# A change to a kernel

A Trainium2 kernel in Tile. Each change is traced through the code before it is run; then its result is given, and at the end why.

## The inputs

From the reference program:

~~~python
D_MODEL = 1024
BATCH = 1
SEQ = 1024
DEPTH = 1
GRID_W = 64
CTX_LEN = 256
FF_HALF = 2816
F_GROUPS = 4
F_GROUP_DIM = 128
F_WIDTH = F_GROUPS * F_GROUP_DIM
M_HEADS = 4
M_HEAD_DIM = 256
M_WIDTH = M_HEADS * M_HEAD_DIM
CONV_K = 3
CHUNK = 128
N_ADA = 9
EPS = 1e-6
COL_F = 0
COL_Q = COL_F + F_WIDTH
COL_K = COL_Q + M_WIDTH
COL_V = COL_K + M_WIDTH
COL_O = COL_V + M_WIDTH
COL_GATES = COL_O + M_WIDTH
COL_BR = COL_GATES + 4 * M_HEADS
IN_WIDTH = COL_BR + 2 * D_MODEL
kernel_name = "hybrid_fourier_mlstm_dit_layer"
_drawn_inputs = setup_inputs
def setup_inputs(seed: int = 0) -> dict:
    key = jax.random.key(seed)
    ks = jax.random.split(key, 20)
    nrm = lambda k, shape, s: jax.random.normal(k, shape, jnp.float32) * s
    D = D_MODEL
    b_in = nrm(ks[10], (DEPTH, IN_WIDTH), 0.02)
    f_bias = jnp.linspace(3.0, 6.0, M_HEADS, dtype=jnp.float32)
    b_in = b_in.at[:, COL_GATES + M_HEADS:COL_GATES + 2 * M_HEADS].add(f_bias)
    b_in = b_in.at[:, COL_GATES + 3 * M_HEADS:COL_GATES + 4 * M_HEADS].add(f_bias)
    return {
        "x": nrm(ks[0], (BATCH, SEQ, D), 1.0),
        "c": nrm(ks[1], (BATCH, D), 1.0),
        "ctx": nrm(ks[2], (BATCH, CTX_LEN, D), 1.0),
        "c_ctx": nrm(ks[3], (D,), 1.0),
        "w_ada": nrm(ks[4], (DEPTH, D, N_ADA * D), D ** -0.5),
        "b_ada": nrm(ks[5], (DEPTH, N_ADA * D), 0.02),
        "norm_g": 1.0 + nrm(ks[6], (DEPTH, 6, D), 0.05),
        "w13_a": nrm(ks[7], (DEPTH, D, 2 * FF_HALF), D ** -0.5),
        "w2_a": nrm(ks[8], (DEPTH, FF_HALF, D), FF_HALF ** -0.5),
        "w_in": nrm(ks[9], (DEPTH, D, IN_WIDTH), D ** -0.5),
        "b_in": b_in,
        "conv_w": nrm(ks[11], (DEPTH, CONV_K, 2 * M_WIDTH), CONV_K ** -0.5),
        "conv_b": nrm(ks[12], (DEPTH, 2 * M_WIDTH), 0.02),
        "head_g": 1.0 + nrm(ks[13], (DEPTH, M_WIDTH), 0.05),
        "w_four": nrm(ks[14], (DEPTH, F_WIDTH, D), F_WIDTH ** -0.5),
        "w_mproj": nrm(ks[15], (DEPTH, M_WIDTH, D), M_WIDTH ** -0.5),
        "w_out": nrm(ks[16], (DEPTH, D, D), D ** -0.5),
        "w13_b": nrm(ks[17], (DEPTH, D, 2 * FF_HALF), D ** -0.5),
        "w2_b": nrm(ks[18], (DEPTH, FF_HALF, D), FF_HALF ** -0.5),
    }
def setup_inputs(seed=0):
    import zlib
    import numpy as np
    out = dict(_drawn_inputs(seed))
    spreads = {}
    factors = {'ctx': 3.633, 'conv_b': 8.0, 'head_g': 3.81}
    for name, (base, spread) in spreads.items():
        noise = np.random.default_rng([zlib.crc32(name.encode()), seed]).standard_normal(out[name].shape)
        drawn = base * np.exp(spread * noise) if base else spread * noise
        out[name] = __import__('jax').numpy.asarray(drawn.astype(out[name].dtype))
    for name, factor in factors.items():
        out[name] = (out[name] * factor).astype(out[name].dtype)
    return out
~~~

## The kernel

This version passes the check below. Parts that the changes do not touch are left out, as marked.

~~~python
import math
from collections import deque
from contextlib import ExitStack
import numpy as np
import concourse.bass as bass
import concourse.tile as tile
from concourse import mybir
F32 = mybir.dt.float32
F32R = mybir.dt.float32r
AF = mybir.ActivationFunctionType
ALU = mybir.AluOpType
P = 128
D = 1024
ND = D // P
SEQ = 1024
CTX = 256
TB = 512
NB = SEQ // TB
FF = 2816
NF = FF // P
HEADS = 4
DH = 256
NCH = SEQ // P
NCC = CTX // P
EPS = 1e-6
C_Q, C_K, C_V, C_O, C_G, C_BR = 512, 1536, 2560, 3584, 4608, 4624
SLOT = 514
NEG = -1.0e30
class Kernel:
    def __init__(self, tc, es, a, out):
        self.tc, self.nc, self.a, self.out = tc, tc.nc, a, out
        pool = lambda name, **kw: es.enter_context(tc.tile_pool(name=name, bufs=1, **kw))
        self.sb = pool("sb")
        self.ps = pool("ps", space=bass.MemoryType.PSUM)
        self.dr = pool("dr", space=bass.MemoryType.DRAM)
        self.n = 0
        self.bg = deque()
        self.ahead = deque()
        self.rate = 1.0
        self.credit = 0.0
    def tick(self, part):
        self.credit = min(self.credit + self.rate * part, 8.0)
        while self.bg and self.credit >= 1.0:
            try:
                next(self.bg[0])
                self.credit -= 1.0
            except StopIteration:
                self.bg.popleft()
    def drain(self):
        while self.bg:
            for _ in self.bg.popleft():
                pass
    def later(self, *gens, rate=1.0):
        self.bg.extend(gens)
        self.rate = rate
    def name(self, s):
        self.n += 1
        return f"{s}_{self.n}"
    def const(self, shape, name, dt=F32):
        return self.sb.tile(shape, dt, tag=name, name=name)
    SLOTS = {"u": 16, "g": 36, "st": 4, "m": 4, "o": 8, "t": 3, "b": 2, "rb": 2, "acc": 1, "ld": 2, "wa": 2}
    def slot(self, tag, dt=F32, shape=None):
        t = self.sb.tile([P, SLOT], dt, tag=tag, bufs=self.SLOTS[tag], name=self.name(tag))
        return t if shape is None else t[:, :shape]
    def s512(self, tag, dt=F32):
        return self.slot(tag, dt)[:, :TB]
    def mm(self):
        return self.ps.tile([P, TB], F32, tag="mm", bufs=4, name=self.name("mm"))
    def aux(self, tag="aux"):
        return self.ps.tile([P, TB], F32, tag=tag, bufs=2, name=self.name(tag))
    def gslot(self, f):
        return self.s512("g" if f < 18 else "st" if f < 20 else "m", F32R)
    def scratch(self, shape, name):
        return self.dr.tile(shape, F32, tag=name, name=name)
    def small(self, shape, name, bufs=2, dt=F32):
        return self.sb.tile(shape, dt, tag=name, bufs=bufs, name=self.name(name))
    def wload(self, srcs):
        raw = self.sb.tile([P, 1024], F32, tag="wr", bufs=3, name=self.name("wr"))
        a = srcs[0].shape[1]
        o = 0
        for x in srcs:
            b = x.shape[2]
            self.nc.sync.dma_start(raw[:, : a * sum(y.shape[2] for y in srcs)].rearrange(
                "p (a b) -> p a b", a=a)[:, :, o : o + b], x)
            o += b
        return raw
    def wunit(self, src):
        nc = self.nc
        srcs = src if isinstance(src, list) else [src]
        a = srcs[0].shape[1]
        bs = [x.shape[2] for x in srcs]
        raw = self.ahead.popleft() if self.ahead else self.wload(srcs)
        hi = self.sb.tile([P, 1024], F32R, tag="wh", bufs=3, name=self.name("wh"))
        lo = self.sb.tile([P, 1024], F32R, tag="wl", bufs=3, name=self.name("wl"))
        rv, hv, lv = (t[:, : a * sum(bs)].rearrange("p (a b) -> p a b", a=a) for t in (raw, hi, lo))
        nc.scalar.copy(hv, rv)
        nc.vector.tensor_tensor(lv, rv, hv.bitcast(F32), op=ALU.subtract)
        return hv, lv
    def split_act(self, hi, lo, src):
        self.nc.scalar.copy(hi, src)
        self.nc.vector.tensor_tensor(lo, src, hi.bitcast(F32), op=ALU.subtract)
    def mm3(self, out, st, mv, first, last):
        sh, sl = st
        mh, ml = mv
        mul = self.nc.tensor.matmul
        mul(out, sh, mh, start=first, stop=False)
        mul(out, sh, ml, start=False, stop=False)
        mul(out, sl, mh, start=False, stop=last)
    def setup(self):
        nc, a = self.nc, self.a
        self.ident = self.const([P, P], "ident")
# ... lines 112 to 121 left out
        nc.gpsimd.memset(self.mhalf, -0.5)
        def rows(parts, n, name, eng):
            t = self.s512("ld")
            r0 = 0
# ... lines 126 to 150 left out
        self.prm = rows(
            [flat(a["conv_w"][0]), a["conv_b"][0], a["head_g"][0], b[C_Q:C_V], b[C_O:C_G], b[C_BR:]],
            112, "cc", nc.gpsimd)
# ... lines 154 to 214 left out
    def ada_cols(self, row, streams, ch, hf):
        nc = self.nc
        pc = self.aux()
        for d in range(4):
            nc.tensor.transpose(pc[:, 2 * d : 2 * d + 2], row[:2, d * P : (d + 1) * P], self.ident[:2, :2])
        j = slice(ch * 8 + hf * 4, ch * 8 + hf * 4 + 4)
        pv = pc[:, :8].rearrange("p (d s) -> p d s", s=2)
        for s in streams:
            nc.vector.tensor_tensor(self.ada[s][:, j], pv[:, :, s], self.b_ada[:, j], op=ALU.add)
    def pre(self, s, i, halves=(0, 1)):
        nc = self.nc
        key = ("pre", s, i)
        if key not in self.sgl:
            self.sgl[key] = self.const([P, ND], f"pre{s}{i}")
        t = self.sgl[key]
        ada, g = self.ada[s], self.norm_g
        o, n = 4 * halves[0], 4 * len(halves)
        nc.vector.scalar_tensor_tensor(
            t[:, o : o + n], ada[:, (3 * i + 1) * 8 + o : (3 * i + 1) * 8 + o + n], 1.0,
            g[:, 2 * i * 8 + o : 2 * i * 8 + o + n], op0=ALU.add, op1=ALU.mult)
        return t, ada[:, 3 * i * 8 : 3 * i * 8 + 8]
    def post(self, s, i):
        nc = self.nc
        t = self.const([P, ND], f"post{s}{i}")
        nc.vector.scalar_tensor_tensor(
            t, self.ada[s][:, (3 * i + 2) * 8 : (3 * i + 3) * 8], 1.0 if i == 1 else 0.5,
            self.norm_g[:, (2 * i + 1) * 8 : (2 * i + 2) * 8], op0=ALU.mult, op1=ALU.mult)
        return t
    def rstd_of(self, ssq, n, width, name=None):
        nc = self.nc
        t = self.small([P, 16], "rs_t", bufs=4)
        nc.vector.tensor_scalar(t[:, :n], ssq, 1.0 / width, EPS, op0=ALU.mult, op1=ALU.add)
        r = self.const([P, n], name) if name else self.small([P, 16], "rs_r", bufs=4)[:, :n]
        nc.gpsimd.tensor_tensor(r, t[:, :n], self.mhalf[:, :n], op=ALU.pow)
        return r
    def rows_bcast(self, rstd, n):
        pt = self.aux()
        for j in range(n):
            self.nc.tensor.matmul(pt[:, j * P : (j + 1) * P], rstd[:, j : j + 1].to_broadcast([P, P]), self.ident,
                                  start=True, stop=True)
        return pt[:, : n * P]
    def sumsq(self, tiles, T, out, name=None):
        nc = self.nc
        acc = self.slot("acc")[:, :T]
        for d in range(ND):
            if d == 0:
                nc.scalar.activation(acc, tiles[d], AF.Square)
            else:
                sq = self.slot("b")[:, :T]
                nc.scalar.activation(sq, tiles[d], AF.Square)
                nc.vector.tensor_tensor(acc, acc, sq, op=ALU.add)
            yield
        n = T // P
        pt = self.aux()
        for j in range(n):
            nc.tensor.matmul(pt[:, j : j + 1], acc[:, j * P : (j + 1) * P], self.ones, start=True, stop=True)
        out.append(self.rstd_of(pt[:, :n], n, D, name))
    def load_x(self, src, T, name, out, keep=False):
        nc = self.nc
        n = T // P
        xT = self.scratch([D, T], f"xT_{name}")
        ssq = self.small([P, 16], "x_ssq")
        tiles = [self.slot("o")[:, :T] for _ in range(ND)] if keep else []
        for j0 in range(0, n, 2):
            xs = {}
            for j in range(2):
                for hf in range(2):
                    x = xs[j, hf] = self.s512("g" if keep else "o")
                    r = (j0 + j) * P
                    nc.sync.dma_start(x, src[r : r + P, hf * TB : (hf + 1) * TB])
                    junk = self.s512("b")
                    q = 2 * (j0 + j) + hf
                    nc.scalar.activation(junk, x, AF.Square, accum_out=ssq[:, q : q + 1])
                yield
            for d0 in range(0, ND, 2):
                pt = self.aux("qc" if d0 % 4 else "aux")
                for i in range(2):
                    for j in range(2):
                        o = i * 256 + j * P
                        c = ((d0 + i) % 4) * P
                        nc.tensor.transpose(pt[:, o : o + P], xs[j, d0 // 4][:, c : c + P], self.ident)
                pv = pt.rearrange("p (i t) -> p i t", i=2)
                tok = slice(j0 * P, (j0 + 2) * P)
                if keep:
                    for i in range(2):
                        nc.scalar.copy(tiles[d0 + i][:, tok], pv[:, i, :])
                else:
                    o = self.s512("o")
                    nc.scalar.copy(o, pt)
                    nc.gpsimd.dma_start(xT[d0 * P : (d0 + 2) * P, tok].rearrange("(i p) t -> p i t", p=P),
                                        o.rearrange("p (i t) -> p i t", i=2))
                yield
        tot = self.small([P, 16], "x_tot")
        sv = ssq[:, : 2 * n].rearrange("p (j h) -> p j h", h=2)
        nc.vector.tensor_tensor(tot[:, :n], sv[:, :, 0], sv[:, :, 1], op=ALU.add)
        out += [xT, self.rstd_of(tot[:, :n], n, D, f"rx_{name}"), tiles]
    def spill(self, scr, tiles):
        for d, t in enumerate(tiles):
            self.nc.sync.dma_start(scr[d * P : (d + 1) * P, :], t)
            yield
    def prenorm(self, tiles, rstd, T, s, i, u, stages=None):
        nc = self.nc
        hi, lo = u
        pt = self.rows_bcast(rstd[0], T // P)
        rb = self.slot("rb")[:, :T]
        nc.scalar.copy(rb, pt)
        if stages is None:
            sc, sh = self.pre(s, i)
        for d in range(ND):
            if stages is not None and d % 4 == 0:
                hf = next(stages)
                sc, sh = self.pre(s, i, (hf,))
# ... lines 327 to 333 left out
    def reload(self, scr, T, c0=0):
        def f(d):
            t = self.slot("ld")[:, :T]
            self.nc.gpsimd.dma_start(t, scr[d * P : (d + 1) * P, c0 : c0 + T])
            return t
        return f
    def new_u(self, tag="u"):
        hs = [self.s512(tag, F32R) for _ in range(ND)]
        ls = [self.s512(tag, F32R) for _ in range(ND)]
        return hs, ls
    def ffn_in(self, w13, uh, ul):
# ... lines 345 to 347 left out
        for f in range(NF):
            ab = []
            for col in (f * P, FF + f * P):
                ww = self.wunit(w[:, :, col : col + P])
                pt = self.mm()
                for k in range(ND):
                    self.tick(1 / 8)
                    self.mm3(pt, (ww[0][:, k, :], ww[1][:, k, :]), (uh[k], ul[k]), k == 0, k == ND - 1)
                ab.append(pt)
            sil = self.s512("t")
            nc.scalar.activation(sil, ab[0], AF.Silu)
            nc.vector.tensor_tensor(sil, ab[1], sil, op=ALU.mult)
            gh, gl = self.gslot(f), self.gslot(f)
            self.split_act(gh, gl, sil)
            g.append((gh, gl))
        return g
    def proj_out(self, w2, g):
# ... lines 365 to 367 left out
        for dp in range(ND // 2):
# ... lines 369 to 372 left out
                    k = k0 + kk
                    self.tick(1 / 4)
                    for j in range(2):
                        c = slice(j * P, (j + 1) * P)
                        self.mm3(pd[j], (wh[:, kk, c], wl[:, kk, c]), g[k], k == 0, k == nk - 1)
            for j in range(2):
                o = self.s512("o")
                self.nc.scalar.copy(o, pd[j])
                res.append(o)
        return res
    def gain(self, s, i):
        if ("post", s, i) not in self.sgl:
            self.sgl["post", s, i] = self.post(s, i)
        return self.sgl["post", s, i]
    def residual(self, o, T, s, i, base, scr=None, c0=0, r=None, name=None):
        nc = self.nc
        q = []
        yield from self.sumsq(o, T, q)
        sg = self.gain(s, i)
        pt = self.rows_bcast(q[0], T // P)
        rb = self.slot("rb")[:, :T]
        nc.scalar.copy(rb, pt)
        for d in range(ND):
            b = base(d)
            yield
            nc.vector.tensor_tensor(o[d], o[d], rb, op=ALU.mult)
            nc.vector.scalar_tensor_tensor(o[d], o[d], sg[:, d : d + 1], b, op0=ALU.mult, op1=ALU.add)
            if scr is not None:
                nc.gpsimd.dma_start(scr[d * P : (d + 1) * P, c0 : c0 + T], o[d])
        if r is not None:
            yield from self.sumsq(o, T, r, name)
    def ffn_ctx_in(self, w13, uh, ul):
        nc = self.nc
        w = w13.rearrange("(k p) c -> p k c", p=P)
        g = []
        for c in range(6):
            wid = 512 if c < 5 else 256
            if c < 5:
                halves = [[self.mm(), self.mm()], [self.mm(), self.mm()]]
            else:
                halves = [[self.mm(), self.mm()]]
            for k0 in range(0, ND, 2):
                cols = [h * FF + c * 512 for h in range(2)]
                wk = w[:, k0 : k0 + 2, :]
                if c < 5:
                    units = [wk[:, :, o : o + 512] for o in cols]
                else:
                    units = [[wk[:, :, o : o + 256] for o in cols]]
                for h, src in enumerate(units):
                    ww = self.wunit(src)
                    for kk in range(2):
                        k = k0 + kk
                        self.tick(1 / 2)
                        for tt in range(2):
                            s = slice(tt * P, (tt + 1) * P)
                            self.mm3(halves[h][tt], (uh[k][:, s], ul[k][:, s]), (ww[0][:, kk, :], ww[1][:, kk, :]),
                                     k == 0, k == ND - 1)
            gt = []
            for tt in range(2):
                pa = halves[0][tt][:, :wid]
                pb = halves[1][tt][:, :wid] if c < 5 else halves[0][tt][:, 256:512]
                sil = self.s512("t")
                nc.scalar.activation(sil[:, :wid], pa, AF.Silu)
                nc.vector.tensor_tensor(sil[:, :wid], pb, sil[:, :wid], op=ALU.mult)
                gt.append(sil)
            for f2 in range(wid // 256):
                pt = self.aux()
                for i in range(2):
                    for tt in range(2):
                        o = i * 256 + tt * P
                        s = (2 * f2 + i) * P
                        nc.tensor.transpose(pt[:, o : o + P], gt[tt][:, s : s + P], self.ident)
                tag = "uuuuggssmmw"[len(g) // 2]
                tag = {"u": "u", "g": "g", "s": "st", "m": "m", "w": "wa"}[tag]
                gh, gl = self.s512(tag, F32R), self.s512(tag, F32R)
                self.split_act(gh, gl, pt)
                for i in range(2):
                    g.append((gh[:, i * 256 : (i + 1) * 256], gl[:, i * 256 : (i + 1) * 256]))
        return g
    def ffn_ctx_out(self, w2, g):
        nc = self.nc
        w = w2.rearrange("(k p) c -> p k c", p=P)
        pd = [[self.mm(), self.mm()], [self.mm(), self.mm()]]
        for k in range(NF):
            wh, wl = self.wunit(w[:, k : k + 1, :])
            self.tick(1)
            for tt in range(2):
                s = slice(tt * P, (tt + 1) * P)
                for h in range(2):
                    c = slice(h * TB, (h + 1) * TB)
                    self.mm3(pd[tt][h], (g[k][0][:, s], g[k][1][:, s]), (wh[:, 0, c], wl[:, 0, c]),
                             k == 0, k == NF - 1)
        ssq = self.small([P, 16], "x_ssq")
        os = []
        for tt in range(2):
            for h in range(2):
                o = self.s512("o")
                nc.vector.tensor_copy(o, pd[tt][h])
                junk = self.s512("b")
                nc.scalar.activation(junk, o, AF.Square, accum_out=ssq[:, 2 * tt + h : 2 * tt + h + 1])
                os.append(o)
        return os, ssq
    def ctx_residual(self, os, ssq, base, scr, r):
        nc = self.nc
        tot = self.small([P, 16], "x_tot")
        sv = ssq[:, :4].rearrange("p (j h) -> p j h", h=2)
        nc.vector.tensor_tensor(tot[:, :2], sv[:, :, 0], sv[:, :, 1], op=ALU.add)
        rstd = self.rstd_of(tot[:, :2], 2, D)
        for tt in range(2):
            for h in range(2):
                nc.vector.tensor_scalar_mul(os[2 * tt + h], os[2 * tt + h], rstd[:, tt : tt + 1])
            yield
        sg = self.gain(1, 0)
        res = []
        for d in range(ND):
            pt = self.aux()
            for tt in range(2):
                c = (d % 4) * P
                nc.tensor.transpose(pt[:, tt * P : (tt + 1) * P], os[2 * tt + d // 4][:, c : c + P], self.ident)
            b = base(d)
            yield
            o = self.slot("o")[:, :CTX]
            nc.vector.scalar_tensor_tensor(o, pt[:, :CTX], sg[:, d : d + 1], b, op0=ALU.mult, op1=ALU.add)
            nc.gpsimd.dma_start(scr[d * P : (d + 1) * P, :], o)
            res.append(o)
        yield from self.sumsq(res, CTX, r, "rc1")
    def conv(self, xs, T, ct, out):
        nc = self.nc
        w = lambda i: self.cv[:, i, ct : ct + 1]
        t = self.slot("t")[:, :T]
        nc.vector.tensor_scalar(t, xs[:, 1 : T + 1], w(1), w(3), op0=ALU.mult, op1=ALU.add)
        nc.vector.scalar_tensor_tensor(t, xs[:, 0:T], w(0), t, op0=ALU.mult, op1=ALU.add)
        nc.vector.scalar_tensor_tensor(t, xs[:, 2 : T + 2], w(2), t, op0=ALU.mult, op1=ALU.add)
        th = self.slot("t")[:, :T]
        nc.scalar.activation(th, t, AF.Tanh, scale=1.0 if ct < 8 else 16.0)
        nc.vector.scalar_tensor_tensor(out, th, 1.0, t, op0=ALU.add, op1=ALU.mult)
    def tok_major(self, wcol, stat, ntt, sinks):
        w = self.a["w_in"][0].rearrange("(k p) c -> p k c", p=P)
        ps = [self.mm() for _ in range(ntt)]
        for k0 in range(0, ND, 2):
            ww = self.wunit(w[:, k0 : k0 + 2, wcol : wcol + 512])
            for kk in range(2):
                k = k0 + kk
                self.tick(1 / 2)
                for tt in range(ntt):
                    self.mm3(ps[tt], stat(k, tt), (ww[0][:, kk, :], ww[1][:, kk, :]), k == 0, k == ND - 1)
        for tt in range(ntt):
            sinks(tt, ps[tt])
    def bias_row(self, col, tag="rb"):
        t = self.s512(tag)
        self.nc.gpsimd.dma_start(t, self.a["b_in"][0][col : col + 512].unsqueeze(0).to_broadcast([P, 512]))
        return t
    def v_sink(self, v, nchunk, base, brow):
        nc = self.nc
        def sink(tt, pt):
            c = base + tt
            for i in range(2):
                t = v[i][c // 2][:, (c % 2) * 257 : (c % 2) * 257 + 257]
                nc.vector.tensor_tensor(t[:, :256], pt[:, i * 256 : (i + 1) * 256], brow[:, i * 256 : (i + 1) * 256],
                                        op=ALU.add)
                nc.gpsimd.memset(t[:, 256:257], 1.0)
        return sink
    def gate_weights(self):
        nc = self.nc
        raw = self.sb.tile([P, 1024], F32, tag="wr", bufs=3, name=self.name("wr"))
        hi = self.sb.tile([P, 1024], F32R, tag="wh", bufs=3, name=self.name("wh"))
        lo = self.sb.tile([P, 1024], F32R, tag="wl", bufs=3, name=self.name("wl"))
# ... lines 540 to 549 left out
    def gate_rows(self, psums, T, m0, full, nm):
        nc = self.nc
        R = 36
        n = T // P
        NC = n * len(psums)
# ... lines 555 to 562 left out
        for hb, ps in enumerate(psums):
# ... lines 564 to 606 left out
        mo = self.const([R, 1], f"mo_{nm}")
# ... lines 608 to 615 left out
        db = self.const([P, 8, NC], f"db_{nm}")
        nc.gpsimd.dma_start(db, ds.unsqueeze(0).to_broadcast([P, 8, NC]))
        nq = 4 if full else 1
        cols = self.const([P, nq, NC, 8], f"cols_{nm}")
        for hb, (b, r, cm, e) in enumerate(halves):
            v3 = lambda t: t.rearrange("p (c t) -> p c t", t=P)
            bc = lambda t: t[:, hb * n : (hb + 1) * n].unsqueeze(2).to_broadcast([R, n, P])
            qs = []
            wk = r
            nc.vector.tensor_tensor(v3(wk), v3(r), bc(ml), op=ALU.subtract)
            nc.scalar.activation(wk, wk, AF.Exp)
            qs.append(wk)
            if full:
                M = cm
# ... lines 630 to 635 left out
                qs += [e, b, M]
            for q, t in enumerate(qs):
                pt = self.aux()
                for j in range(n):
                    nc.tensor.transpose(pt[:, j * R : (j + 1) * R], t[:, j * P : (j + 1) * P], self.ident[:R, :R])
                pv = pt[:, : n * R].rearrange("p (c r) -> p c r", r=R)
                for i, c in enumerate((0, 32)):
                    nc.vector.tensor_copy(cols[:, q, hb * n : (hb + 1) * n, i * 4 : i * 4 + 4], pv[:, :, c : c + 4])
        return cols, rs, db, mo
    def state_keys(self, ktok, wk):
        kw = self.small([P, DH], "kw")
        self.nc.scalar.activation(kw, ktok, AF.Copy, scale=wk)
        return kw
    def state_step(self, kw, vaug, dec, C, new):
        nc = self.nc
        for i in range(2):
            pt = self.aux()
            nc.tensor.matmul(pt[:, :257], kw[:, i * P : (i + 1) * P], vaug, start=True, stop=True)
            s = slice(i * 257, (i + 1) * 257)
            if C is None:
                nc.vector.tensor_copy(new[:, s], pt[:, :257])
            else:
                nc.vector.scalar_tensor_tensor(new[:, s], C[:, s], dec, pt[:, :257], op0=ALU.mult, op1=ALU.add)
    def ctx_project(self, u):
        nc = self.nc
        uh, ul = u
        stat = lambda k, tt: (uh[k][:, tt * P : (tt + 1) * P], ul[k][:, tt * P : (tt + 1) * P])
        gw = self.gate_weights()
        pg = self.mm()
        for k in range(ND):
            self.mm3(pg[:100, :CTX], (gw[0][:, k, :], gw[1][:, k, :]), (uh[k], ul[k]), k == 0, k == ND - 1)
        gates = self.gate_rows([pg], CTX, None, False, "c")
        kt = [self.slot("u") for _ in range(HEADS)]
        va = [self.slot("o") for _ in range(HEADS)]
        for c in range(2):
            raw = [None, None]
            def sink(tt, pt):
                raw[tt] = self.s512("u")
                nc.scalar.copy(raw[tt], pt)
            self.tok_major(C_K + c * 512, stat, 2, sink)
            for f in range(4):
                ct = 4 * c + f
                pt = self.aux()
                for tt in range(2):
                    nc.tensor.transpose(pt[:, tt * P : (tt + 1) * P], raw[tt][:, f * P : (f + 1) * P], self.ident)
                xs = self.slot("wa")
                nc.gpsimd.memset(xs[:, 0:1], 0.0)
                nc.gpsimd.memset(xs[:, CTX + 1 : CTX + 2], 0.0)
                nc.scalar.activation(xs[:, 1 : CTX + 1], pt[:, :CTX], AF.Identity, bias=self.prm[:, 80 + ct : 81 + ct])
                kf = self.slot("ld")[:, :CTX]
                self.conv(xs, CTX, 8 + ct, kf)
                pt = self.aux()
                for tt in range(2):
                    nc.tensor.transpose(pt[:, tt * P : (tt + 1) * P], kf[:, tt * P : (tt + 1) * P], self.ident)
                h, i = ct // 2, ct % 2
                dst = kt[h][:, :512].rearrange("p (c d) -> p c d", c=2)[:, :, i * P : (i + 1) * P]
                nc.vector.tensor_copy(dst, pt[:, :256].rearrange("p (c d) -> p c d", c=2))
        for c in range(2):
            br = self.bias_row(C_V + c * 512)
            self.tok_major(C_V + c * 512, stat, 2, self.v_sink([[va[2 * c]], [va[2 * c + 1]]], 2, 0, br))
        cols, rs, db, mo = gates
        self.cst = self.scratch([HEADS * 2, P, SLOT], "cst")
        for h in range(HEADS):
            for d in range(2):
                C = None
                i = d * 4 + h
                for c in ((0, 1), (1, 0))[d]:
                    N = C if C is not None else self.slot("st")
                    kw = self.state_keys(kt[h][:, c * 256 : (c + 1) * 256], cols[:, 0, c, i : i + 1])
                    self.state_step(kw, va[h][:, c * 257 : (c + 1) * 257], db[:, i, c : c + 1], C, N)
                    C = N
                nc.gpsimd.dma_start(self.cst[h * 2 + d], C)
        self.m0 = mo
    def feat_major(self, col, u2, sink):
        w = self.a["w_in"][0].rearrange("(k p) c -> p k c", p=P)
        ww = self.wunit(w[:, :, col : col + P])
        ps = [self.mm() for _ in range(NB)]
        for b in range(NB):
            for k in range(ND):
                self.tick(1 / 16)
                self.mm3(ps[b], (ww[0][:, k, :], ww[1][:, k, :]), (u2[b][0][k], u2[b][1][k]), k == 0, k == ND - 1)
        sink(ps)
    def gate_proj(self, col, pc, scr, r, u2):
        nc = self.nc
        def sink(ps):
            for b in range(NB):
                t = self.s512("b")
                nc.scalar.activation(t, ps[b], AF.Tanh, bias=self.hp[:, pc : pc + 1], scale=0.5)
                nc.gpsimd.dma_start(scr[r * P : (r + 1) * P, b * TB : (b + 1) * TB], t)
        self.feat_major(col, u2, sink)
    def qk_proj(self, ct, u2):
        nc = self.nc
        outs = [self.s512("u") for _ in range(NB)]
        def sink(ps):
            xs = [self.slot("wa") for _ in range(NB)]
            bias = self.prm[:, 72 + ct : 73 + ct]
            ev = lambda o, i: nc.scalar.activation(o, i, AF.Identity, bias=bias)
            nc.gpsimd.memset(xs[0][:, 0:1], 0.0)
            nc.gpsimd.memset(xs[1][:, TB + 1 : TB + 2], 0.0)
            ev(xs[0][:, 1 : TB + 1], ps[0])
            ev(xs[1][:, 1 : TB + 1], ps[1])
            nc.vector.tensor_copy(xs[1][:, 0:1], xs[0][:, TB : TB + 1])
            nc.vector.tensor_copy(xs[0][:, TB + 1 : TB + 2], xs[1][:, 1:2])
            for b in range(NB):
                self.conv(xs[b], TB, ct, outs[b])
        self.feat_major(C_Q + ct * P, u2, sink)
        return outs
    def mlstm_head(self, h, q, k, v, gates):
        nc = self.nc
        cols, rs, db, _ = gates
        at = lambda t, i, c: t[i][c // 4][:, (c % 4) * P : (c % 4 + 1) * P]
        col = lambda qn, c, d: cols[:, qn, c, d * 4 + h : d * 4 + h + 1]
        col2 = lambda qn, c: cols[:, qn, c, :].rearrange("p (d h) -> p d h", d=2)[:, :, h]
        st = []
        for d in range(2):
            t = self.slot("st")
            nc.sync.dma_start(t, self.cst[h * 2 + d])
            st.append(t)
        ktok = [None] * 4
        kt = lambda c: ktok[c // 2][:, (c % 2) * 256 : (c % 2) * 256 + 256]
        va = lambda c: v[c // 2][:, (c % 2) * 257 : (c % 2) * 257 + 257]
        def tokens(c):
            if ktok[c // 2] is None:
                ktok[c // 2] = self.slot("g")
            pt = self.aux()
            for i in range(2):
                nc.tensor.transpose(pt[:, i * P : (i + 1) * P], at(k, i, c), self.ident)
            nc.scalar.copy(kt(c), pt[:, :256])
        Cf = st[0]
        Cb = {NCH - 1: st[1]}
        kw = {}
# ... lines 767 to 779 left out
        def weights(c):
            A, B = self.s512("m"), self.s512("m")
            W = A[:, :256].rearrange("p (d s) -> p d s", d=2)
            SW = A[:, 256:512].rearrange("p (d s) -> p d s", d=2)
# ... lines 784 to 789 left out
            S = self.aux()
# ... lines 791 to 818 left out
            work[c] = A, B, den
        def turn(c):
            A, B, den = work[c]
            pt = self.aux()
            nc.tensor.transpose(pt[:, :P], B[:, :P], self.ident)
            nc.scalar.copy(B[:, P : 2 * P], pt[:, :P])
        def values(c):
            A, B, den = work[c]
            hh = B[:, 256:512]
            pv = self.aux()
            nc.tensor.matmul(pv[:, :DH], B[:, P : 2 * P], va(c)[:, :DH], start=True, stop=True)
            nc.vector.tensor_tensor(hh, pv[:, :DH], hh, op=ALU.add)
            nc.scalar.activation(A[:, :DH], hh, AF.Square, accum_out=den[:, 10:11])
            rstd = self.rstd_of(den[:, 10:11], 1, DH)
            nc.vector.tensor_scalar_mul(hh, hh, rstd)
        def store(c):
            A, B, den = work.pop(c)
            hh = B[:, 256:512]
            pt = self.aux()
            for i in range(2):
                nc.tensor.transpose(pt[:, i * P : (i + 1) * P], hh[:, i * P : (i + 1) * P], self.ident)
            hT = B[:, :256].rearrange("p (i t) -> p i t", i=2)
            for i in range(2):
                j = 64 + 2 * h + i
                nc.scalar.activation(hT[:, i, :], pt[:, i * P : (i + 1) * P], AF.Copy, scale=self.hp[:, j : j + 1])
            dst = self.hn[h * DH : (h + 1) * DH, c * P : (c + 1) * P].rearrange("(i p) t -> p i t", p=P)
            nc.gpsimd.dma_start(dst, hT)
        while q[1] is None:
            yield
        kw[0] = self.state_keys(kt(0), col(0, 0, 0))
        for c in range(NCH + 1):
            if c < NCH:
                weights(c)
                yield
                turn(c)
            if c > 0:
                store(c - 1)
            yield
            if c < NCH:
                values(c)
                if c + 1 < NCH - 1:
                    kw[c + 1] = self.state_keys(kt(c + 1), col(0, c + 1, 0))
                yield
    def fourier_cols(self, u2):
        nc = self.nc
        kc = self.s512("m")
        nc.sync.dma_start(kc[:, :256], self.a["dft64"])
        self.z1 = [self.scratch([SEQ, 512], f"z1_{i}") for i in range(2)]
        br = self.bias_row(0, "st")
        for b in range(NB):
            def sink(tt, pt):
                z = self.s512("t")
                nc.vector.tensor_tensor(z, pt, br, op=ALU.add)
                for i in range(2):
                    po = self.aux()
                    nc.tensor.matmul(po, kc[:, i * P : (i + 1) * P], z, start=True, stop=True)
                    o = self.s512("t")
                    nc.scalar.copy(o, po)
                    r0 = b * TB + tt * P
                    nc.gpsimd.dma_start(self.z1[i][r0 : r0 + P, :], o)
            self.tok_major(0, lambda k, tt: (u2[b][0][k][:, tt * P : (tt + 1) * P], u2[b][1][k][:, tt * P : (tt + 1) * P]),
                           4, sink)
    def fourier_rest(self):
        nc = self.nc
        kr, kh = self.s512("rb"), self.s512("rb")
        nc.sync.dma_start(kr, self.a["dft16"])
        nc.sync.dma_start(kh[:, :256], self.a["dft128"])
        self.yf = self.scratch([4, P, 8, P], "yf")
        for j in range(8):
            zz = []
            for i in range(2):
                t = self.s512("ld")
                nc.sync.dma_start(t, self.z1[i].rearrange("(r c) h -> r c h", c=64)[:, j * 8 : (j + 1) * 8, :])
                zz.append(t)
            Y = [self.s512("acc"), self.s512("b")]
            for g2 in range(2):
                pt = self.mm()
                for gg in range(2):
                    g = 2 * g2 + gg
                    for i in range(2):
                        nc.tensor.matmul(pt[:, gg * 256 : (gg + 1) * 256], zz[i][:, g * P : (g + 1) * P],
                                         kr[:, i * 256 : (i + 1) * 256], start=i == 0, stop=i == 1)
                pv = pt.rearrange("p (g i t) -> p g i t", g=2, i=2)
                for i in range(2):
                    dst = Y[i].rearrange("p (g t) -> p g t", g=4)[:, 2 * g2 : 2 * g2 + 2, :]
                    (nc.scalar.copy if i else nc.vector.tensor_copy)(dst, pv[:, :, i, :])
            pt = self.mm()
            for i in range(2):
                nc.tensor.matmul(pt, kh[:, i * P : (i + 1) * P], Y[i], start=i == 0, stop=i == 1)
            o = self.s512("b")
            nc.scalar.copy(o, pt)
            nc.gpsimd.dma_start(self.yf[:, :, j, :].rearrange("g p t -> p g t"), o.rearrange("p (g t) -> p g t", g=4))
    def merge(self, b):
# ... lines 912 to 914 left out
        for g in range(4):
            t = self.s512("ld")
            src = self.yf[g].rearrange("p j (r c) -> p j r c", c=8)[:, :, b * 8 : (b + 1) * 8, :]
            nc.gpsimd.dma_start(t.rearrange("p (j r c) -> p j r c", j=8, r=8), src)
            tv = t.rearrange("p (j r c) -> p r j c", j=8, r=8)
            h, l = self.s512("g", F32R), self.s512("g", F32R)
            v = lambda x: x.rearrange("p (r j c) -> p r j c", r=8, j=8)
            nc.scalar.copy(v(h), tv)
            nc.vector.tensor_tensor(v(l), tv, v(h).bitcast(F32), op=ALU.subtract)
            yf.append((h, l))
        for d in range(ND):
            rows = slice(d * P, (d + 1) * P)
            t, o = self.s512("ld"), self.s512("wa")
            nc.gpsimd.dma_start(t, self.hn[rows, c0 : c0 + TB])
            nc.gpsimd.dma_start(o, self.th_o[rows, c0 : c0 + TB])
# ... lines 930 to 961 left out
    def store_out(self, hs, b):
        nc = self.nc
        for j in range(TB // P):
            for hf in range(2):
                pt = self.aux()
                for i in range(4):
                    nc.tensor.transpose(pt[:, i * P : (i + 1) * P], hs[hf * 4 + i][:, j * P : (j + 1) * P], self.ident)
                o = self.s512("t")
                (nc.scalar.copy if hf else nc.vector.tensor_copy)(o, pt)
                r = b * TB + j * P
                nc.gpsimd.dma_start(self.out[0, r : r + P, hf * TB : (hf + 1) * TB], o)
                yield
    def to_tokens(self, scr, b, dst):
        nc = self.nc
        for d in range(ND):
# ... lines 977 to 1064 left out
        def enter(b):
            u2.append(self.new_u("g"))
            yield from self.prenorm(self.reload(self.h1, TB, b * TB), r1[b], TB, 0, 1, u2[b])
        self.later(enter(0), enter(1), rate=1.0)
# ... lines 1069 to 1071 left out
        self.later(self.ctx_residual(os, ssq, self.reload(xc[0], CTX), self.h1c, rc1), rate=2.0)
# ... lines 1073 to 1082 left out
        self.later(self.prenorm(self.reload(self.h1c, CTX), rc1, CTX, 1, 1, uc), rate=2.0)
# ... lines 1084 to 1086 left out
        gates = self.gate_rows(pg, TB, self.m0, True, "l")
# ... lines 1088 to 1137 left out
_INS = ["x", "c", "ctx", "c_ctx", "w_ada", "b_ada", "norm_g", "w13_a", "w2_a", "w_in", "b_in", "conv_w", "conv_b",
        "head_g", "w_four", "w_mproj", "w_out", "w13_b", "w2_b"]
def constants():
    def cs(n):
        i = np.arange(n)
        ph = 2.0 * np.pi * ((i[:, None] * i[None, :]) % n) / n
        return np.cos(ph), np.sin(ph)
# ... lines 1145 to 1157 left out
def emit(tc, a, out):
    with ExitStack() as es:
        k = Kernel(tc, es, a, out)
        k.run()
        return k
def kernel(**inputs):
# ... lines 1164 to 1169 left out
    for n, x in host.items():
        arrays[f"in_{n}_dram"] = x
        a[n] = nc.dram_tensor(f"in_{n}_dram", x.shape, mybir.dt.from_np(x.dtype), kind="ExternalInput").ap()
    out = nc.dram_tensor("out_0_dram", (1, SEQ, D), F32, kind="ExternalOutput").ap()
# ... lines 1174 to 1178 left out
~~~

## The check

Each version is built for the chip and then run in the instruction-level simulator with its race detector on. The run must end, and the outputs must be finite and agree with the reference within bounds. A version can fail by a data race, a semaphore race, a deadlock, NaN or inf, wrong values, a read of memory that it has not written, or a refusal by the build. The simulator fills memory that was never written with NaN and refuses most reads of bytes that still belong to an earlier tile. Tile gives a tile its slot at its first write; tiles of one tag take their slots in the order in which the code first writes them, while other ready work may be reordered; a deadlock over slots is found when the kernel is built.

## Change 1, to the kernel above

~~~diff
--- before.py
+++ after.py
@@ -36,9 +36,19 @@
         self.n = 0
         self.bg = deque()
         self.ahead = deque()
+        self.deferred = deque()
         self.rate = 1.0
         self.credit = 0.0
+    def defer(self, fn, parts=1.0):
+        self.deferred.append([parts, fn])
+    def flush(self):
+        while self.deferred:
+            self.deferred.popleft()[1]()
     def tick(self, part):
+        for d in self.deferred:
+            d[0] -= part
+        while self.deferred and self.deferred[0][0] <= 0:
+            self.deferred.popleft()[1]()
         self.credit = min(self.credit + self.rate * part, 8.0)
         while self.bg and self.credit >= 1.0:
             try:
@@ -47,9 +57,11 @@
             except StopIteration:
                 self.bg.popleft()
     def drain(self):
+        self.flush()
         while self.bg:
             for _ in self.bg.popleft():
                 pass
+            self.flush()
     def later(self, *gens, rate=1.0):
         self.bg.extend(gens)
         self.rate = rate
@@ -269,6 +281,7 @@
         for j in range(n):
             nc.tensor.matmul(pt[:, j : j + 1], acc[:, j * P : (j + 1) * P], self.ones, start=True, stop=True)
         out.append(self.rstd_of(pt[:, :n], n, D, name))
+        yield
     def load_x(self, src, T, name, out, keep=False):
         nc = self.nc
         n = T // P
@@ -388,6 +401,8 @@
         nc = self.nc
         q = []
         yield from self.sumsq(o, T, q)
+        yield
+        yield
         sg = self.gain(s, i)
         pt = self.rows_bcast(q[0], T // P)
         rb = self.slot("rb")[:, :T]
@@ -435,20 +450,22 @@
                 nc.scalar.activation(sil[:, :wid], pa, AF.Silu)
                 nc.vector.tensor_tensor(sil[:, :wid], pb, sil[:, :wid], op=ALU.mult)
                 gt.append(sil)
-            for f2 in range(wid // 256):
-                pt = self.aux()
-                for i in range(2):
-                    for tt in range(2):
-                        o = i * 256 + tt * P
-                        s = (2 * f2 + i) * P
-                        nc.tensor.transpose(pt[:, o : o + P], gt[tt][:, s : s + P], self.ident)
-                tag = "uuuuggssmmw"[len(g) // 2]
-                tag = {"u": "u", "g": "g", "s": "st", "m": "m", "w": "wa"}[tag]
-                gh, gl = self.s512(tag, F32R), self.s512(tag, F32R)
-                self.split_act(gh, gl, pt)
-                for i in range(2):
-                    g.append((gh[:, i * 256 : (i + 1) * 256], gl[:, i * 256 : (i + 1) * 256]))
+            self.defer(lambda gt=gt, n=wid // 256: self.ctx_turn(gt, n, g))
         return g
+    def ctx_turn(self, gt, n, g):
+        nc = self.nc
+        for f2 in range(n):
+            pt = self.aux()
+            for i in range(2):
+                for tt in range(2):
+                    o = i * 256 + tt * P
+                    s = (2 * f2 + i) * P
+                    nc.tensor.transpose(pt[:, o : o + P], gt[tt][:, s : s + P], self.ident)
+            tag = {"u": "u", "g": "g", "s": "st", "m": "m", "w": "wa"}["uuuuggssmmw"[len(g) // 2]]
+            gh, gl = self.s512(tag, F32R), self.s512(tag, F32R)
+            self.split_act(gh, gl, pt)
+            for i in range(2):
+                g.append((gh[:, i * 256 : (i + 1) * 256], gl[:, i * 256 : (i + 1) * 256]))
     def ffn_ctx_out(self, w2, g):
         nc = self.nc
         w = w2.rearrange("(k p) c -> p k c", p=P)
@@ -482,6 +499,7 @@
             for h in range(2):
                 nc.vector.tensor_scalar_mul(os[2 * tt + h], os[2 * tt + h], rstd[:, tt : tt + 1])
             yield
+        yield
         sg = self.gain(1, 0)
         res = []
         for d in range(ND):
@@ -667,45 +685,61 @@
         gates = self.gate_rows([pg], CTX, None, False, "c")
         kt = [self.slot("u") for _ in range(HEADS)]
         va = [self.slot("o") for _ in range(HEADS)]
+        self.cst = self.scratch([HEADS * 2, P, SLOT], "cst")
+        self.m0 = gates[3]
+        def key_in(f, c, raw):
+            ct = 4 * c + f
+            pt = self.aux()
+            for tt in range(2):
+                nc.tensor.transpose(pt[:, tt * P : (tt + 1) * P], raw[tt][:, f * P : (f + 1) * P], self.ident)
+            xs = self.slot("wa")
+            nc.gpsimd.memset(xs[:, 0:1], 0.0)
+            nc.gpsimd.memset(xs[:, CTX + 1 : CTX + 2], 0.0)
+            nc.scalar.activation(xs[:, 1 : CTX + 1], pt[:, :CTX], AF.Identity, bias=self.prm[:, 80 + ct : 81 + ct])
+            kf = self.slot("ld")[:, :CTX]
+            self.conv(xs, CTX, 8 + ct, kf)
+            self.defer(lambda: key_out(ct, kf), 2.0)
+        def key_out(ct, kf):
+            pt = self.aux()
+            for tt in range(2):
+                nc.tensor.transpose(pt[:, tt * P : (tt + 1) * P], kf[:, tt * P : (tt + 1) * P], self.ident)
+            h, i = ct // 2, ct % 2
+            dst = kt[h][:, :512].rearrange("p (c d) -> p c d", c=2)[:, :, i * P : (i + 1) * P]
+            nc.vector.tensor_copy(dst, pt[:, :256].rearrange("p (c d) -> p c d", c=2))
         for c in range(2):
             raw = [None, None]
-            def sink(tt, pt):
+            def sink(tt, pt, raw=raw):
                 raw[tt] = self.s512("u")
                 nc.scalar.copy(raw[tt], pt)
             self.tok_major(C_K + c * 512, stat, 2, sink)
             for f in range(4):
-                ct = 4 * c + f
-                pt = self.aux()
-                for tt in range(2):
-                    nc.tensor.transpose(pt[:, tt * P : (tt + 1) * P], raw[tt][:, f * P : (f + 1) * P], self.ident)
-                xs = self.slot("wa")
-                nc.gpsimd.memset(xs[:, 0:1], 0.0)
-                nc.gpsimd.memset(xs[:, CTX + 1 : CTX + 2], 0.0)
-                nc.scalar.activation(xs[:, 1 : CTX + 1], pt[:, :CTX], AF.Identity, bias=self.prm[:, 80 + ct : 81 + ct])
-                kf = self.slot("ld")[:, :CTX]
-                self.conv(xs, CTX, 8 + ct, kf)
-                pt = self.aux()
-                for tt in range(2):
-                    nc.tensor.transpose(pt[:, tt * P : (tt + 1) * P], kf[:, tt * P : (tt + 1) * P], self.ident)
-                h, i = ct // 2, ct % 2
-                dst = kt[h][:, :512].rearrange("p (c d) -> p c d", c=2)[:, :, i * P : (i + 1) * P]
-                nc.vector.tensor_copy(dst, pt[:, :256].rearrange("p (c d) -> p c d", c=2))
+                self.defer(lambda f=f, c=c, raw=raw: key_in(f, c, raw), 0.5 + f)
         for c in range(2):
             br = self.bias_row(C_V + c * 512)
             self.tok_major(C_V + c * 512, stat, 2, self.v_sink([[va[2 * c]], [va[2 * c + 1]]], 2, 0, br))
+            if c == 0:
+                self.flush()
+            self.later(self.ctx_states((2 * c, 2 * c + 1), kt, va, gates), rate=3.0)
+        self.drain()
+    def ctx_states(self, heads, kt, va, gates):
+        nc = self.nc
         cols, rs, db, mo = gates
-        self.cst = self.scratch([HEADS * 2, P, SLOT], "cst")
-        for h in range(HEADS):
-            for d in range(2):
-                C = None
-                i = d * 4 + h
-                for c in ((0, 1), (1, 0))[d]:
-                    N = C if C is not None else self.slot("st")
-                    kw = self.state_keys(kt[h][:, c * 256 : (c + 1) * 256], cols[:, 0, c, i : i + 1])
-                    self.state_step(kw, va[h][:, c * 257 : (c + 1) * 257], db[:, i, c : c + 1], C, N)
-                    C = N
+        todo = [(h, d, c) for h in heads for d in range(2) for c in ((0, 1), (1, 0))[d]]
+        keys = lambda h, d, c: self.state_keys(kt[h][:, c * 256 : (c + 1) * 256],
+                                               cols[:, 0, c, d * 4 + h : d * 4 + h + 1])
+        kw = deque([keys(*todo[0])])
+        C = None
+        for n, (h, d, c) in enumerate(todo):
+            i = d * 4 + h
+            if n + 1 < len(todo):
+                kw.append(keys(*todo[n + 1]))
+            N = self.slot("st") if n % 2 == 0 else C
+            self.state_step(kw.popleft(), va[h][:, c * 257 : (c + 1) * 257], db[:, i, c : c + 1],
+                            C if n % 2 else None, N)
+            C = N
+            if n % 2:
                 nc.gpsimd.dma_start(self.cst[h * 2 + d], C)
-        self.m0 = mo
+            yield
     def feat_major(self, col, u2, sink):
         w = self.a["w_in"][0].rearrange("(k p) c -> p k c", p=P)
         ww = self.wunit(w[:, :, col : col + P])
@@ -869,12 +903,13 @@
             def sink(tt, pt):
                 z = self.s512("t")
                 nc.vector.tensor_tensor(z, pt, br, op=ALU.add)
+                self.defer(lambda z=z, r0=b * TB + tt * P: turn(z, r0), 0.5 + 0.5 * tt)
+            def turn(z, r0):
                 for i in range(2):
                     po = self.aux()
                     nc.tensor.matmul(po, kc[:, i * P : (i + 1) * P], z, start=True, stop=True)
                     o = self.s512("t")
                     nc.scalar.copy(o, po)
-                    r0 = b * TB + tt * P
                     nc.gpsimd.dma_start(self.z1[i][r0 : r0 + P, :], o)
             self.tok_major(0, lambda k, tt: (u2[b][0][k][:, tt * P : (tt + 1) * P], u2[b][1][k][:, tt * P : (tt + 1) * P]),
                            4, sink)
~~~

### Trace

1. Hunks in order.
- `__init__`, `defer`, `flush`, `tick`: a queue `deferred` of `[parts, fn]`; `tick` lowers every count and emits functions from the front while the front count is at most 0.
- `drain`: calls `flush` first and after each generator.
- `sumsq`, `residual`, `ctx_residual`: extra `yield`s; no new instruction.
- `ffn_ctx_in`: the transposes and `split_act` move to `ctx_turn`, deferred by 1.0; tags "t" (3 slots), "aux", "u/g/st/m/wa"; list `g`.
- `ctx_project`: `key_in` deferred by `0.5 + f`, `key_out` by 2.0; tags "wa" (2), "ld" (2), "t", "aux", "u"; the state loop becomes the generator `ctx_states`; tags "kw" (2), "st" (4), DRAM `cst`.
- `fourier_cols`: the matmuls on `z` move to `turn`, deferred by `0.5 + 0.5 * tt`; tag "t" holds `z` and `o`.

2. `ffn_ctx_in`, tag "t". Each chunk has 4 `k0` trips, 2 units and 2 `kk`, so 16 calls of `tick(1/2)`; chunk 5 has one unit and 8 calls. `ctx_turn` of chunk c is emitted at the second tick of chunk c+1, long before the next `sil = self.s512("t")`. Two `gt` tiles of three slots are held over two ticks. If a background generator held two "t" tiles at once in that gap, the second would need a `gt` slot; whether one does is in `run` and `prenorm`, which are left out.

3. Is `g` complete when it is read? `ffn_ctx_in` returns with 20 entries, since chunk 5 is still queued at count 1.0. In `ffn_ctx_out`, `self.tick(1)` at k=0 brings the count to 0 before the first `mm3`, and `ctx_turn(gt, 1, g)` appends entries 20 and 21 to the same list, with `len(g) // 2` = 10, tag "w". `g[20]` is first read at k=20. `gt` is bound by `gt=gt`, so each call sees its own chunk.

4. `ctx_project`, the queue by hand. `tok_major` gives 8 ticks of 1/2. After K chunk 0 the queue is `key_in` f=0..3 at 0.5, 1.5, 2.5, 3.5. During K chunk 1:
- tick 1: `key_in(0)` writes `kf0` ("ld"); `key_out(0)` is appended at 2.0, behind f=1..3.
- tick 3: `key_in(1)` writes `kf1`; `key_out(1)` appended.
- tick 5: `key_in(2)` (2.5 minus 5 halves = 0) writes `kf2`. `key_out(0)` has also reached 0, but it stands behind `key_in(3)`, whose count is 1.0, and `while self.deferred and self.deferred[0][0] <= 0` stops at the front.
- tick 7: `key_in(3)` writes `kf3`; then `key_out(0)`, `key_out(1)` (2.0 minus 4 halves = 0) are emitted; `key_out(2)` is at 1.0.
So four "ld" tiles are written in the code before the first reader of `kf0`, and `"ld": 2`.

5. Does that close a cycle, or only delay? `kf2` is first written by the last line of `conv`, `scalar_tensor_tensor(out, th, 1.0, t, ...)`, and needs the slot of `kf0`. `kf0` is released after the transposes of `key_out(0)`, which write `pt = self.aux()`. The "aux" tiles in code order are those of `key_in(0)`, `(1)`, `(2)`, `(3)`, then `key_out(0)`. The tile of `key_in(3)` is written by transposes of `raw[tt]`, which need only a free "aux" slot. The tile of `key_in(2)` is released by the `AF.Identity` activation into `xs2`; `xs2` needs the "wa" slot of `xs0`, freed once `conv(0)` has read it. That frees one "aux" slot while `key_in(3)` holds the other, so `key_out(0)` gets its tile, reads `kf0` and writes `kt[0]`. Its "u" slot depends on the totals from left-out `run`. With reordering of ready work, the scheduler has a way through here, so this hunk is not shown to deadlock. K chunk 1 repeats the pattern during V chunk 0, with `self.flush()` emitting the remainder, including the `key_out` calls appended during the flush.

6. `ctx_states`. `todo` for heads (0,1) is (0,0,0),(0,0,1),(0,1,1),(0,1,0),(1,0,0),... Even n takes a new "st" slot with `C` passed as None; odd n updates in place and stores `cst[h*2+d]`, the same order as `((0, 1), (1, 0))[d]`. Two "kw" tiles are live against `bufs=2`: at n=1 the tile for n=2 needs the slot of n=0, whose matmuls are already emitted. `kt` is complete after the flush at c=0; `va[2c]`, `va[2c+1]` are written by the sinks before `later`. `self.drain()` ends the function with all eight `cst` rows stored.

7. `fourier_cols`, tag "t". `tok_major` ends with `for tt in range(ntt): sinks(tt, ps[tt])` with `ntt` = 4, and this loop has no `tick`. The sink now only writes `z` and defers. For b=0 the code writes `z0`, `z1`, `z2`, `z3` in a row, all from `self.s512("t")`, with `"t": 3`. `turn(z0)` is emitted at the first tick of b=1, after `z3`.

8. Can `z3` get a slot? It needs one of `z0..z2` released. Each has two readers, the matmuls i=0 and i=1 of its `turn`, each into a new `po = self.aux()`; "aux" has `bufs=2`.
- `turn(z0)`, i=0: `po` takes one slot; its only reader is `nc.scalar.copy(o, po)`, the first write of `o`, a "t" tile that comes after `z3` in code order and so cannot be written before `z3`.
- i=1: `po` takes the second slot, provided earlier "aux" tiles are released. The matmul depends on `z0` and `kc` only, so it can run ahead.
- Both readers of `z0` are then done, and `z0` is released. `z3` takes that slot. The guess of a stall at `z3` itself is therefore wrong.

9. The next tile decides. After `z3` is written, the three "t" slots hold `z1`, `z2`, `z3`. The first `o` of `turn(z0)` needs a fourth. `z1` is released only after the matmuls of `turn(z1)`, which need an "aux" slot. Both "aux" slots hold the `po` tiles of `turn(z0)`, and each is released only by its copy into an `o`. The cycle is: `o` waits for a "t" slot, held by `z1..z3`; their readers wait for an "aux" slot, held by `po`; the readers of `po` wait for `o`. No other order avoids it: "aux" tiles are first written in code order, so `turn(z1)` cannot take one ahead of `turn(z0)`, and `o` cannot precede `z3`. Before the change each sink held one `z` and two `o`, exactly three slots.

10. Remaining place: the `turn` calls of b=1 stay queued when `fourier_cols` returns; whether a tick or `drain` precedes the reads of `z1` in `fourier_rest` is in `run`, left out. That would matter only in a run. The extra `yield`s move emission points and add no access.

11. Weighing. The slot cycle of step 9 follows from printed lines, `"t": 3` and `bufs=2` on "aux", and holds on every schedule; a deadlock over slots is found at build. Step 4 overcommits "ld" and could stall earlier, which would be the same kind of failure. Step 10 is only possible and comes later. The version is expected to fail with a deadlock when it is built.

Verdict before the run: it deadlocks (chance of passing: 4 in 100).

### Result

The version deadlocked.

~~~text
DeadlockException: Deadlock detected!
Tile gr0_1844_8861 (needed by I-8867, InstMemset from kernel.py::577) is waiting for a slot of tag 'gr0' of pool 'sb' (bufs=1); all of that tag's slots are held by gr0_1658_8168.
Tile gr1_1845_8862 (needed by I-8868, InstMemset from kernel.py::577) is waiting for a slot of tag 'gr1' of pool 'sb' (bufs=1); all of that tag's slots are held by gr1_1659_8169.
Tile gr2_1846_8863 (needed by I-8869, InstMemset from kernel.py::577) is waiting for a slot of tag 'gr2' of pool 'sb' (bufs=1); all of that tag's slots are held by gr2_1660_8170.
Tile gr3_1847_8864 (needed by I-8870, InstMemset from kernel.py::577) is waiting for a slot of tag 'gr3' of pool 'sb' (bufs=1); all of that tag's slots are held by gr3_1661_8171.
Tile gr4_1848_8865 (needed by I-8871, InstMemset from kernel.py::577) is waiting for a slot of tag 'gr4' of pool 'sb' (bufs=1); all of that tag's slots are held by gr4_1662_8172.
Tile wa_1716_8396 (needed by I-8397, InstMemset from kernel.py::696) is waiting for a slot of tag 'wa' of pool 'sb' (bufs=2); all of that tag's slots are held by wa_1700_8330, wa_1708_8363.
Tile ld_1621_8035 (needed by I-8036, InstDMACopy from kernel.py::350) is waiting for a slot of tag 'ld' of pool 'sb' (bufs=2); all of that tag's slots are held by ld_1614_7993, ld_1619_8017.
Tile t_1585_7857 (needed by I-7858, InstTensorCopy from kernel.py::912) is waiting for a slot of tag 't' of pool 'sb' (bufs=3); all of that tag's slots are held by t_1574_7839, t_1575_7841, t_1576_7843.
Tile aux_1589_7880 (needed by I-7881, InstMatmult from kernel.py::910) is waiting for a slot of tag 'aux' of pool 'ps' (bufs=2); all of that tag's slots are held by aux_1584_7855, aux_1586_7860.
Tile wr_1686_8279 (needed by I-8280, InstDMACopy from kernel.py::95) is waiting for a slot of tag 'wr' of pool 'sb' (bufs=3); all of that tag's slots are held by wr_1653_8131, wr_1680_8243, wr_1683_8261.
[cut]
~~~

## Trying a fix

Step 9 found it: `t_1585` is the first `o`; t_1574, t_1575, t_1576 are `z1` to `z3`; aux_1584 and aux_1586 are the `po` tiles blocking `aux_1589`. The message is cut. A repair must leave one `z` pending per new `z`. The printed "ld" queue of step 4 can drain.

~~~diff
--- before.py
+++ after.py
@@ -904,5 +904,6 @@
                 z = self.s512("t")
                 nc.vector.tensor_tensor(z, pt, br, op=ALU.add)
-                self.defer(lambda z=z, r0=b * TB + tt * P: turn(z, r0), 0.5 + 0.5 * tt)
+                self.flush()
+                self.defer(lambda z=z, r0=b * TB + tt * P: turn(z, r0), 0.5)
             def turn(z, r0):
                 for i in range(2):
~~~

Each sink now emits the previous `turn` after writing its own `z`, so at most two `z` tiles are live and one "t" slot serves an `o`. No space is added. The last `turn` of b=1 stays queued until a tick or `drain`; that one precedes `fourier_rest` is likely but rests on left-out lines. A second stall over "ld" in `ctx_project`, hidden so far, is the main risk; there `key_out(0)` can overtake the waiting `conv`. Chance of passing: 80 in 100.

The patched version passed the check.

The build ended, outputs agreed, and the "ld" queue of step 4 drained; nothing ran on a chip. The patch cures the fault but gives up most of the spread over ticks in `fourier_cols`: three of four `turn` calls per block are emitted in the sink loop. "A repair must leave one `z`" is too strong: space aside, by the count of step 9 a fourth "t" slot would break the cycle too, though no run shows it. "Each sink" is false at tt=0, where nothing is queued. The forecast's `fourier_rest` order was guessed from left-out lines.

## Why change 1 failed

The deciding rule is the check's: tiles of one tag are first written in code order. With it goes that Tile gives a slot back only after its tile's last use. The counts come from the code. Before the change both matmuls on each `z`, and both copies into `o`, stood in the code before the write of the next `z`, so the three "t" slots sufficed.

On a chip. The build stops while the instructions are being ordered, so no program exists and nothing reaches a chip.

The trace in hindsight. Step 9 decided it, and step 8 rightly dropped the guess of a stall at `z3`. Step 11 was wrong that the "ld" overcommit of step 4 could stall earlier: the `key_in` tile of line 696 has a later id than the tiles of `turn`, so `key_in` is emitted after the first `turn` calls of `fourier_cols`. The tick counts of steps 2 to 4 recount correctly. Step 5 was wrong about the second round. `key_out(2)` and `key_out(3)` still stand in front when V chunk 0 begins, so the first two `key_in` calls of K chunk 1 both come at tick 3. The last one comes at tick 7, so no `key_out` is appended during the flush. Steps 2, 5 and 10 rested on left-out `run` and `prenorm`. The patched version keeps the deferred `ctx_turn` and the four "ld" tiles, and it passed, so those two doubts close for the check. Of step 10 it keeps only the last `turn` of b=1 queued at return, and the run bears out that this one reaches `z1` before the reads.

To carry over. When the readers of a tile are deferred past code that writes more tiles of the same tag, count the tiles written before the first reader against that tag's slots. Then check whether those readers wait, directly or through a second tag such as "aux", for a later tile of the first tag. Without such a cycle the excess only delays, as with the "ld" tiles of step 4.
